# A change to a kernel

A Trainium2 kernel in Tile. Each change is traced through the code before it is run; then its result is given, and at the end why.

## The inputs

From the reference program:

~~~python
D_MODEL = 2048
BATCH = 1
SEQ = 256
DEPTH = 1
ATTN_HEADS = 8
HEAD_DIM = 128
ATTN_WIDTH = ATTN_HEADS * HEAD_DIM
CONV_WIDTH = D_MODEL // 2
CONV_K = 3
MOBA_BLOCK = 256
MOBA_TOP_K = 3
QUERY_CHUNK = 64
D_FF = 4 * D_MODEL
PLE_DIM = 256
RMS_EPS = 1e-6
IN_SIZES = (ATTN_WIDTH, ATTN_WIDTH, ATTN_WIDTH, CONV_WIDTH, CONV_WIDTH, CONV_WIDTH, D_MODEL, D_MODEL)
IN_COLS = sum(IN_SIZES)
kernel_name = 'hybrid_moba_shortconv_block'
_drawn_inputs = setup_inputs
def setup_inputs(seed: int = 0) -> dict:
    key = jax.random.key(seed)
    ks = jax.random.split(key, 16)
    f32 = jnp.float32
    def nrm(k, shape, scale):
        return jax.random.normal(k, shape, f32) * scale
    def gain(k, shape):
        return 1.0 + 0.05 * jax.random.normal(k, shape, f32)
    return {
        'x': nrm(ks[0], (BATCH, SEQ, D_MODEL), 1.0),
        'p': nrm(ks[1], (DEPTH, BATCH, SEQ, PLE_DIM), 1.0),
        'g_mix': gain(ks[2], (DEPTH, D_MODEL)),
        'w_in': nrm(ks[3], (DEPTH, D_MODEL, IN_COLS), D_MODEL ** -0.5),
        'g_q': gain(ks[4], (DEPTH, HEAD_DIM)),
        'g_k': gain(ks[5], (DEPTH, HEAD_DIM)),
        'w_conv': nrm(ks[6], (DEPTH, CONV_K, CONV_WIDTH), CONV_K ** -0.5),
        'w_attn_out': nrm(ks[7], (DEPTH, ATTN_WIDTH, D_MODEL), ATTN_WIDTH ** -0.5),
        'w_conv_out': nrm(ks[8], (DEPTH, CONV_WIDTH, D_MODEL), CONV_WIDTH ** -0.5),
        'w_o': nrm(ks[9], (DEPTH, D_MODEL, D_MODEL), D_MODEL ** -0.5),
        'g_mlp': gain(ks[10], (DEPTH, D_MODEL)),
        'w_up': nrm(ks[11], (DEPTH, D_MODEL, D_FF), D_MODEL ** -0.5),
        'w_down': nrm(ks[12], (DEPTH, D_FF, D_MODEL), D_FF ** -0.5),
        'g_ple': gain(ks[13], (DEPTH, D_MODEL)),
        'w_ple_gate': nrm(ks[14], (DEPTH, D_MODEL, D_MODEL), D_MODEL ** -0.5),
        'w_ple_proj': nrm(ks[15], (DEPTH, PLE_DIM, D_MODEL), PLE_DIM ** -0.5),
    }
def setup_inputs(seed=0):
    import zlib
    import numpy as np
    out = dict(_drawn_inputs(seed))
    spreads = {}
    factors = {'g_q': 8.0, 'g_k': 8.0, 'g_ple': 23.076}
    for name, (base, spread) in spreads.items():
        noise = np.random.default_rng([zlib.crc32(name.encode()), seed]).standard_normal(out[name].shape)
        drawn = base * np.exp(spread * noise) if base else spread * noise
        out[name] = __import__('jax').numpy.asarray(drawn.astype(out[name].dtype))
    for name, factor in factors.items():
        out[name] = (out[name] * factor).astype(out[name].dtype)
    return out
~~~

## The kernel

This version passes the check below.

~~~python
from contextlib import ExitStack
import concourse.bass as bass
import concourse.tile as tile
from concourse import mybir
from concourse.masks import make_causal_mask, make_identity
from concourse._compat import with_exitstack
F32 = mybir.dt.float32
F32R = mybir.dt.float32r
AF = mybir.ActivationFunctionType
ALU = mybir.AluOpType
AX = mybir.AxisListType
PSUM = bass.MemoryType.PSUM
N_SLOT = 45
P = 128
S = 256
D = 2048
NT = S // P
HEADS = 8
HD = 128
CW = 512
KU = 4
UNIT = 2048
HALF = UNIT // 2
EPS = 1e-6
SCALE = HD ** -0.5
MASKED = -3.0e38
G_MIX, G_MLP, G_PLE, G_Q, G_K, W_CONV = 0, 16, 32, 48, 49, 50
N_VEC = W_CONV + 24
@with_exitstack
def hybrid_block_kernel(ctx: ExitStack, tc: tile.TileContext, ins: dict, out: bass.AP):
    nc = tc.nc
    const = ctx.enter_context(tc.tile_pool(name="const", bufs=1))
    wp = ctx.enter_context(tc.tile_pool(name="wp", bufs=7))
    bp = ctx.enter_context(tc.tile_pool(name="bp", bufs=N_SLOT))
    sm = ctx.enter_context(tc.tile_pool(name="sm", bufs=2))
    pp = ctx.enter_context(tc.tile_pool(name="pp", bufs=1, space=PSUM))
    dram = ctx.enter_context(tc.tile_pool(name="dram", bufs=1, space=bass.MemoryType.DRAM))
    def slot(shape, dtype, name):
        return bp.tile(shape, dtype, tag="slot", name=name)
    banks = {"acc": [0, 1, 2, 3, 4, 5], "tr": [6, 7]}
    def psum(kind, shape, name):
        i = banks[kind].pop(0)
        banks[kind].append(i)
        return pp.tile(shape, F32, tag=f"b{i}", name=name)
    def bank(name):
        return psum("acc", [P, CW], name)
    ordered = [False]
    def inorder(ins):
        return tc.keep_in_program_order(ins) if ordered[0] else ins
    def act(*args, **kw):
        return inorder(nc.scalar.activation(*args, **kw))
    def mm(*args, **kw):
        return inorder(nc.tensor.matmul(*args, **kw))
    def load(*args):
        return inorder(nc.sync.dma_start(*args))
    class vec_ops:
        def __getattr__(self, name):
            return lambda *args, **kw: inorder(getattr(nc.vector, name)(*args, **kw))
    dve = vec_ops()
    vec = const.tile([P, N_VEC], F32, name="vec")
    nc.scalar.dma_start(vec, ins["vec"])
    half = const.tile([P, 8], F32, name="half")
    dve.memset(half, -0.5)
    warm = const.tile([P, 8], F32, name="warm")
    act(warm, half, AF.Copy)
    ident = const.tile([P, P], F32, name="ident")
    make_identity(nc, ident)
    ones = const.tile([P, P], F32, name="ones")
    nc.gpsimd.memset(ones, 1.0)
    mask = const.tile([P, 3, P], F32, name="mask")
    make_causal_mask(nc, mask[:, 0, :], MASKED)
    nc.gpsimd.memset(mask[:, 1, :], 0.0)
    make_causal_mask(nc, mask[:, 2, :], MASKED)
    def col(i):
        return vec[:, i:i + 1]
    def rsqrt_mean(dst, sumsq, n, k):
        dve.tensor_scalar(dst, sumsq, 1.0 / n, EPS, op0=ALU.mult, op1=ALU.add)
        nc.gpsimd.tensor_tensor(dst, dst, half[:, :k], op=ALU.pow)
    def high(hi, src):
        act(hi, src, AF.Copy)
    def low(lo, src, hi):
        dve.tensor_sub(lo, src, hi.bitcast(F32))
    def split(hi, lo, src, gain=None):
        if gain is None:
            act(hi, src, AF.Copy)
            dve.tensor_sub(lo, src, hi.bitcast(F32))
        else:
            act(hi, src, AF.Copy, scale=gain)
            dve.scalar_tensor_tensor(lo, src, gain, hi.bitcast(F32), op0=ALU.mult, op1=ALU.subtract)
    def xsplit(xs, k, src, gain=None, room=None):
        x = slot([P, 2, S], F32R, "x") if room is None else room
        split(x[:, 0, :], x[:, 1, :], src, gain)
        xs[k] = x
    pending = []
    def run_pending(n):
        for _ in range(min(n, len(pending))):
            pending.pop(0)()
    def split_half(raw, step=HALF, between=None):
        hi = wp.tile([P, HALF], F32R, tag="hi", name="w_hi")
        lo = wp.tile([P, HALF], F32R, tag="lo", name="w_lo")
        for i in range(0, HALF, step):
            if between:
                between(i // step)
            split(hi[:, i:i + step], lo[:, i:i + step], raw[:, i:i + step])
        return hi, lo
    def load_unit(w):
        raw = wp.tile([P, UNIT], F32, tag="raw", name="raw", bufs=4)
        load(raw, w)
        return [split_half(raw[:, h * HALF:(h + 1) * HALF]) for h in range(2)]
    def load_half(w):
        raw = wp.tile([P, HALF], F32, tag="raw", name="raw", bufs=4)
        load(raw, w)
        return split_half(raw)
    def load_rows(w):
        raw = wp.tile([P, UNIT], F32, tag="raw", name="raw", bufs=4)
        load(raw.rearrange("p (n f) -> p n f", n=4), w.rearrange("n p f -> p n f"))
        src = raw.rearrange("p (n k m) -> p k n m", n=4, k=KU)
        halves = []
        for h in range(2):
            hi = wp.tile([P, HALF], F32R, tag="hi", name="w_hi")
            lo = wp.tile([P, HALF], F32R, tag="lo", name="w_lo")
            view = [t.rearrange("p (k n m) -> p k n m", n=4, k=2) for t in (hi, lo)]
            for j in range(2):
                split(view[0][:, j], view[1][:, j], src[:, 2 * h + j])
            halves.append((hi, lo))
        return halves
    def rows(units, xs, name, pops=1):
        nu = len(units)
        ps = [bank(f"ps_{name}_{t}") for t in range(NT)]
        for u, unit in enumerate(units):
            wt = unit()
            for j in range(KU):
                k = KU * u + j
                hi, lo = (p[:, (j % 2) * CW:(j % 2 + 1) * CW] for p in wt[j // 2])
                for t in range(NT):
                    xh, xl = (xs[k][:, i, t * P:(t + 1) * P] for i in range(2))
                    mm(ps[t], xh, hi, start=k == 0, stop=False)
                    mm(ps[t], xh, lo, start=False, stop=False)
                    mm(ps[t], xl, hi, start=False, stop=k == KU * nu - 1)
            run_pending(pops)
        return ps
    def qkv(c, loader=load_unit):
        return [lambda u=u: loader(ins["w_qkv"][c, u]) for u in range(4)]
    def tiles(wname, n, us=range(4)):
        w = ins[wname]
        return [lambda u=u: load_rows(w[n:n + 4, :, u * CW:(u + 1) * CW]) for u in us]
    def tile_of(wt, part, i):
        return wt[i // 8][part][:, (i % 8) * P:(i % 8 + 1) * P]
    def cols(wt, xs, name, at=0, nk=16, flush=None, ps=None):
        ps = bank(f"ps_{name}") if ps is None else ps
        def high(k):
            mm(ps, tile_of(wt, 0, at + k), xs[k].rearrange("p a s -> p (a s)"), start=k == 0, stop=k == nk - 1)
        for k in range(nk - 1):
            if k == flush:
                run_pending(len(pending))
            high(k)
        for k in range(nk):
            mm(ps[:, S:], tile_of(wt, 1, at + k), xs[k][:, 0, :], start=False, stop=False)
        high(nk - 1)
        return ps
    def summed(wt, xs, name, at=0, nk=16):
        ps = bank(f"ps_{name}")
        for k in range(nk):
            for part, i in ((0, 0), (0, 1), (1, 0)):
                mm(ps[:, :S], tile_of(wt, part, at + k), xs[k][:, i, :], start=(k, part, i) == (0, 0, 0), stop=k == nk - 1 and part == 1)
        return ps
    def total(dst, ps):
        act(dst, ps[:, S:], AF.Copy)
        dve.tensor_add(dst, ps[:, :S], dst)
    def temp(name):
        return sm.tile([P, S], F32, tag="temp", name=name, bufs=10)
    def square_sum(ss, i, src):
        if i == 0:
            act(ss, src, AF.Square)
        else:
            sq = sm.tile([P, 2, S], F32, tag="sq", name="sq", bufs=1)
            act(sq, src, AF.Square)
            dve.tensor_add(ss, ss, sq)
    def rstd_columns(ss, name):
        ps = psum("tr", [P, NT], f"ps_ss_{name}")
        for t in range(NT):
            for i in range(2):
                mm(ps[:, t:t + 1], ss[:, i, t * P:(t + 1) * P], ones[:, 0:1], start=i == 0, stop=i == 1)
        rstd = const.tile([P, NT], F32, name=f"rstd_{name}")
        rsqrt_mean(rstd, ps, D, NT)
        return rstd
    def rstd_rows(rstd, name):
        diag = slot([P, NT, P], F32, f"diag_{name}")
        for t in range(NT):
            dve.tensor_scalar_mul(diag[:, t, :], ident, rstd[:, t:t + 1])
        ps = psum("tr", [P, S], f"ps_rstd_{name}")
        mm(ps, ones, diag.rearrange("p t s -> p (t s)"), start=True, stop=True)
        row = const.tile([P, S], F32, name=f"rstd_row_{name}")
        act(row, ps, AF.Copy)
        return row
    xT, st0, xraw = {}, {}, {}
    ss0 = slot([P, 2, S], F32, "ss0")
    def load_first(w):
        raw = wp.tile([P, UNIT], F32, tag="raw", name="raw", bufs=4)
        at = len(xraw)
        for i in range(KU):
            load(raw[:, i * CW:(i + 1) * CW], w[:, i * CW:(i + 1) * CW])
            if i % 2 == 0:
                u = at + i // 2
                xraw[u] = slot([P, 2, S], F32, f"x_{u}")
                src = ins["xT"][u].rearrange("p (k s) -> p k s", s=S)
                if u == 0:
                    for k in range(2):
                        load(xraw[u][:, k, :], src[:, k, :])
                else:
                    load(xraw[u], src)
        def split_x(k):
            xsplit(xT, k, xraw[k // 2][:, k % 2, :], col(G_MIX + k))
        return [split_half(raw[:, h * HALF:(h + 1) * HALF], CW, lambda i: split_x(2 * (at + h) + i)) for h in range(2)]
    def x_stats():
        for u in range(8):
            pending.append(lambda u=u: square_sum(ss0, u, xraw[u]))
        pending.append(lambda: st0.update(col=rstd_columns(ss0, "mix")))
        pending.append(lambda: st0.update(row=rstd_rows(st0["col"], "mix")))
    qs, ks, vs = {}, {}, {}
    def tokens(ps, name):
        parts = []
        for t in range(NT):
            raw = slot([P, CW], F32, f"{name}_{t}")
            act(raw, ps[t], AF.Copy, scale=st0["col"][:, t:t + 1])
            parts.append(raw)
        return parts
    def qk_evac(ps, name):
        parts = tokens(ps, name)
        ssq = sm.tile([P, NT, 4], F32, tag="ssqh", name=f"ssq_{name}")
        for t in range(NT):
            junk = sm.tile([P, HD], F32, tag="junk", name="junk", bufs=1)
            for h in range(4):
                act(junk, parts[t][:, h * HD:(h + 1) * HD], AF.Square, accum_out=ssq[:, t, h:h + 1])
        rinv = sm.tile([P, NT, 4, 1], F32, tag="rinvh", name=f"rinv_{name}")
        rsqrt_mean(rinv.rearrange("p t h o -> p (t h o)"), ssq.rearrange("p t h -> p (t h)"), HD, NT * 4)
        for t in range(NT):
            heads = parts[t].rearrange("p (h d) -> p h d", d=HD)
            dve.tensor_mul(heads, heads, rinv[:, t].to_broadcast([P, 4, HD]))
        return parts
    attnT = {}
    def head(h):
        c, o = h // 4, (h % 4) * HD
        st = {}
        def qk_transpose():
            ps = psum("tr", [P, 2, S], f"tr_qk_{h}")
            for i, src in enumerate((qs[c], ks[c])):
                for t in range(NT):
                    nc.tensor.transpose(ps[:, i, t * P:(t + 1) * P], src[t][:, o:o + HD], ident)
            qk = slot([P, 2, S], F32, f"qkT_{h}")
            for i, g in enumerate((G_Q, G_K)):
                act(qk[:, i, :], ps[:, i, :], AF.Copy, scale=col(g))
            st["qk"] = qk
        def scores():
            qk = st["qk"]
            ps = psum("tr", [P, 3, P], f"ps_s_{h}")
            mm(ps[:, 0, :], qk[:, 0, :P], qk[:, 1, :P], start=True, stop=True)
            mm(ps[:, 1:3, :], qk[:, 0, P:], qk[:, 1, :], start=True, stop=True)
            s = slot([P, 3, P], F32, f"s_{h}")
            dve.scalar_tensor_tensor(s, ps, SCALE, mask, op0=ALU.mult, op1=ALU.add)
            nmax = sm.tile([P, NT], F32, tag="nmax", name=f"nmax_{h}")
            den = sm.tile([P, NT], F32, tag="den", name=f"den_{h}")
            for t, part in enumerate((s[:, 0, :], s[:, 1:3, :].rearrange("p a b -> p (a b)"))):
                dve.tensor_reduce(nmax[:, t:t + 1], part, axis=AX.X, op=ALU.max, negate=True)
                act(part, part, AF.Exp, bias=nmax[:, t:t + 1], accum_out=den[:, t:t + 1])
            dve.reciprocal(den, den)
            dve.tensor_scalar_mul(s[:, 0, :], s[:, 0, :], den[:, 0:1])
            dve.tensor_scalar_mul(s[:, 1:3, :], s[:, 1:3, :], den[:, 1:2])
            st["p"] = s
        def p_transpose():
            ps = psum("tr", [P, 3, P], f"tr_p_{h}")
            for i in range(3):
                nc.tensor.transpose(ps[:, i, :], st["p"][:, i, :], ident)
            pT = slot([P, 3, P], F32, f"pT_{h}")
            act(pT, ps, AF.Copy)
            st["pT"] = pT
        def values():
            pT = st["pT"]
            ps = psum("tr", [P, S], f"ps_o_{h}")
            mm(ps, vs[c][0][:, o:o + HD], pT[:, 0:2, :], start=True, stop=False)
            mm(ps[:, P:], vs[c][1][:, o:o + HD], pT[:, 2, :], start=False, stop=True)
            xsplit(attnT, h, ps)
        pending.extend((qk_transpose, scores, p_transpose, values))
    for c in range(2):
        if c == 0:
            ps_q = rows(qkv(0, load_first), xT, "q0")
            x_stats()
            ps_k = rows(qkv(2), xT, "k0", pops=3)
            qs[c], ks[c] = qk_evac(ps_q, "q0"), qk_evac(ps_k, "k0")
        else:
            qs[c] = qk_evac(rows(qkv(1), xT, "q1"), "q1")
            ks[c] = qk_evac(rows(qkv(3), xT, "k1"), "k1")
        vs[c] = tokens(rows(qkv(4 + c), xT, f"v{c}"), f"v{c}")
        for h in range(4 * c, 4 * c + 4):
            head(h)
    w_in = ins["w_in"]
    row0 = st0["row"]
    convT = {}
    for j in range(8):
        cc, cx, cb = temp("cc"), temp("cx"), temp("cb")
        for i, dst in ((1, cc), (2, cx), (0, cb)):
            total(dst, cols(load_unit(w_in[8 * i + j]), xT, f"conv{i}_{j}"))
            dve.tensor_mul(dst, dst, row0)
            run_pending(1)
        u = sm.tile([P, S + 2], F32, tag="u", name=f"u_{j}")
        nc.gpsimd.memset(u[:, 0:2], 0.0)
        dve.tensor_mul(u[:, 2:], cc, cx)
        y = temp("y")
        act(y, u[:, 2:], AF.Copy, scale=col(W_CONV + 16 + j))
        dve.scalar_tensor_tensor(y, u[:, 1:S + 1], col(W_CONV + 8 + j), y, op0=ALU.mult, op1=ALU.add)
        dve.scalar_tensor_tensor(y, u[:, 0:S], col(W_CONV + j), y, op0=ALU.mult, op1=ALU.add)
        dve.tensor_mul(y, y, cb)
        xsplit(convT, j, y)
    def transposed(n, src, done):
        ps = psum("tr", [P, 2, S], f"tr_{n}")
        for i in range(2):
            o = (n + i) % 4 * P
            for t in range(NT):
                nc.tensor.transpose(ps[:, i, t * P:(t + 1) * P], src[t][:, o:o + P], ident)
        done(n, ps)
    mT = {}
    def split_m(n, ps):
        room = wp.tile([P, 2, 2, S], F32R, tag="t", name="x_m", bufs=2) if n < 4 else None
        for i in range(2):
            xsplit(mT, n + i, ps[:, i, :], room=None if room is None else room[:, i])
    for c in range(4):
        gates = []
        for i in range(2):
            ps = rows(tiles("w_in", 24 + 16 * i + 4 * c), xT, f"g{i}_{c}", pops=2)
            g = [slot([P, CW], F32, f"g{i}_{c}_{t}") for t in range(NT)]
            for t in range(NT):
                act(g[t], ps[t], AF.Sigmoid, scale=st0["col"][:, t:t + 1])
            gates.append(g)
        run_pending(len(pending))
        for i, xs in enumerate((attnT, convT)):
            ps = rows(tiles("w_branch", 4 * c, range(2 * i, 2 * i + 2)), xs, f"y{i}_{c}")
            for t in range(NT):
                dve.tensor_mul(gates[i][t], ps[t], gates[i][t])
        for t in range(NT):
            dve.tensor_add(gates[0][t], gates[0][t], gates[1][t])
        for n in (4 * c, 4 * c + 2):
            pending.append(lambda n=n, m=gates[0]: transposed(n, m, split_m))
    r = {}
    def add_to_r(n, src):
        dst = r[n // 2][:, n % 2, :]
        for i in range(2):
            dve.tensor_add(dst, src[:, i * S:(i + 1) * S], dst)
    for u in range(8):
        r[u] = slot([P, 2, S], F32, f"r_{u}")
        load(r[u], ins["xT"][u].rearrange("p (k s) -> p k s", s=S))
    hT = {}
    ss1 = slot([P, 2, S], F32, "ss1")
    r_kept = [dram.tile([P, 2, S], F32, tag=f"r{u}", name=f"r_kept_{u}") for u in range(8)]
    for n in range(16):
        add_to_r(n, cols(load_unit(ins["w_o"][n]), mT, f"o_{n}", flush=12))
        xsplit(hT, n, r[n // 2][:, n % 2, :], col(G_MLP + n))
        if n % 2 == 1:
            square_sum(ss1, n // 2, r[n // 2])
            nc.gpsimd.dma_start(r_kept[n // 2], r[n // 2])
    LEAD = 6
    hP = {}
    row1 = None
    ss2 = slot([P, 2, S], F32, "ss2")
    uT, u_raw, wS, sums, wU, evac = {}, {}, {}, {}, {}, {}
    banks["acc"], banks["tr"] = [4, 5, 6], [2, 3]
    prod = {}
    units = []
    for q in range(4):
        units += [("up", i) for i in range(16 * q + (q > 0), 16 * q + 16 + (q < 3))]
        units += [("dn", (q, n)) for n in range(8, 16)]
    up_at = {i: g for g, (kind, i) in enumerate(units) if kind == "up"}
    NU = len(units)
    units += [("pg", (n, n + 1)) for n in range(0, LEAD, 2)]
    gates = {}
    todo = [(j, x) for j in range(32) for x in range(4)]
    staged = []
    for g in range(NU + 1):
        kind = units[min(g, NU - 1)][0]
        quota = 2 if kind == "dn" or g >= 76 and g % 2 == 0 else 1
        some = []
        while todo and len(some) < quota and up_at[2 * todo[0][0] + 1] + 3 <= g:
            some.append(todo.pop(0))
        staged.append(some)
    assert not todo
    def stages(g):
        return staged[g] if 0 <= g < len(staged) else ()
    def load_halves(raw, gates, h):
        for i, n in enumerate(gates):
            load(raw[:, i * HALF:(i + 1) * HALF], ins["w_ple_gate"][n][:, h * HALF:(h + 1) * HALF])
    def gate_part(n, wt, ks, first):
        ps = gates[n]
        def high_part(k):
            mm(ps, wt[0][:, k % 8 * P:(k % 8 + 1) * P], hP[k].rearrange("p a s -> p (a s)"), start=first and k == ks[0], stop=not first and k == ks[-1])
        for k in ks if first else ks[:-1]:
            high_part(k)
        for k in ks:
            mm(ps[:, S:], wt[1][:, k % 8 * P:(k % 8 + 1) * P], hP[k][:, 0, :], start=False, stop=False)
        if not first:
            high_part(ks[-1])
    def load_raw(g):
        if g < len(units):
            kind, i = units[g]
            wU[g] = [wp.tile([P, UNIT], F32, tag="raw", name="raw", bufs=4)]
            if kind == "pg":
                load_halves(wU[g][0], i, 1)
            else:
                load(wU[g][0], ins["w_up"][i] if kind == "up" else ins["w_down"][16 * i[0] + i[1]])
    def half_tiles(name):
        return tuple(wp.tile([P, HALF], F32R, tag=t, name=f"{name}_{t}") for t in ("hi", "lo"))
    def unit_half(g, h):
        if g >= len(units):
            return (lambda: None,) * 2
        raw = wU[g][0][:, h * HALF:(h + 1) * HALF]
        hi, lo = half_tiles("w")
        wU[g].append((hi, lo))
        return lambda: high(hi, raw), lambda: low(lo, raw, hi)
    def load_pair(j):
        q, k = j // 8, 2 * (j % 8)
        raw = wp.tile([P, 4, CW], F32, tag="raw", name="raw_s", bufs=4)
        for i, (n, d) in enumerate(((0, 0), (4, 1), (4, 0), (0, 1))):
            src = ins["w_down"][16 * q + n:16 * q + n + 4, :, (k + d) * P:(k + d + 1) * P]
            load(raw[:, i, :].rearrange("p (n m) -> p n m", n=4), src.rearrange("n p m -> p n m"))
        wS[j] = {"raw": raw}
    def sum_u(j):
        a11, a12, a21, a22 = (u_raw[2 * j + k][:, t * P:(t + 1) * P] for t in range(2) for k in range(2))
        s = slot([P, 4, P], F32, "s_raw")
        dve.tensor_add(s[:, 0, :], a21, a22)
        dve.tensor_sub(s[:, 1, :], s[:, 0, :], a11)
        dve.tensor_sub(s[:, 2, :], a11, a21)
        dve.tensor_sub(s[:, 3, :], a12, s[:, 1, :])
        sums[j] = s
    def keep(w, names, hi, lo):
        for i, name in enumerate(names):
            w[name] = hi[:, i * CW:(i + 1) * CW], lo[:, i * CW:(i + 1) * CW]
    def stage(j, x):
        w = wS[j]
        flat = "p a f -> p (a f)"
        if x == 0:
            if j not in sums:
                sum_u(j)
            hi, lo = half_tiles("b")
            keep(w, ("B11", "B22"), hi, lo)
            s = sums.pop(j)
            sh, sl = (slot([P, 4, P], F32R, f"s_{i}") for i in range(2))
            for i in range(4):
                w[f"S{i + 1}"] = sh[:, i, :], sl[:, i, :]
            return [], [(hi, lo, w["raw"][:, 0:2, :].rearrange(flat)), (sh, sl, s)]
        if x == 1:
            raw = w["raw"]
            t = w["t13"] = wp.tile([P, 2, CW], F32, tag="t", name="t13", bufs=2)
            hi, lo = half_tiles("t13")
            keep(w, ("T1", "T3"), hi, lo)
            return [lambda: dve.tensor_sub(t, raw[:, 0:2, :], raw[:, 2:3, :].to_broadcast([P, 2, CW]))], [(hi, lo, t.rearrange(flat))]
        if x == 2:
            raw, t13 = w["raw"], w["t13"]
            t = w["t24"] = wp.tile([P, 2, CW], F32, tag="t", name="t24", bufs=2)
            hi, lo = (slot([P, CW], F32R, f"b21_{n}") for n in range(2))
            w["B21"] = hi, lo
            return [
                lambda: dve.tensor_add(t[:, 0, :], raw[:, 1, :], t13[:, 0, :]),
                lambda: dve.tensor_sub(t[:, 1, :], t[:, 0, :], raw[:, 3, :]),
            ], [(hi, lo, raw[:, 3, :])]
        hi, lo = half_tiles("t24")
        keep(w, ("T2", "T4"), hi, lo)
        more = [lambda: sum_u(j + 1)] if j + 1 < 32 and 2 * j + 3 in u_raw else []
        return more, [(hi, lo, w["t24"].rearrange(flat))]
    def make_stages(some):
        made = [(x, *stage(j, x)) for j, x in some]
        for _, do, _ in made:
            for work in do:
                work()
        splits = [t for x in (0, 2, 3, 1) for y, _, ts in made if y == x for t in ts]
        for hi, _, src in splits:
            high(hi, src)
        for hi, lo, src in splits:
            low(lo, src, hi)
    PRODUCTS = ((("P1", "A11", "B11", 0, 3), ("P3", "S4", "B22", 0, 3)),
                (("P5", "S1", "T1", 0, 3), ("P7", "S3", "T3", 0, 2)),
                (("P7", "S3", "T3", 2, 3), ("P2", "A12", "B21", 0, 3)),
                (("P6", "S2", "T2", 0, 3), ("P4", "A22", "T4", 0, 3)))
    def products(j, x):
        for name, a, b, n0, n1 in PRODUCTS[x]:
            if j == 0 and n0 == 0:
                prod[name] = pp.tile([P, CW], F32, tag=f"b{int(name[1]) - 1}", name=name)
            if a[0] == "A":
                at = slice((int(a[1]) - 1) * P, int(a[1]) * P)
                xs = [uT[2 * j + int(a[2]) - 1][:, h, at] for h in range(2)]
            else:
                xs = wS[j][a]
            for n in range(n0, n1):
                mm(prod[name], xs[n == 2], wS[j][b][n == 1], start=(j, n) == (0, 0), stop=(j, n) == (31, 2))
    def evacuated(ps, name):
        st = slot([P, CW], F32, name)
        act(st, ps, AF.Copy)
        return st
    def up_sum(k, st):
        a = u_raw[k] = temp("a")
        dve.tensor_add(a, st[:, :S], st[:, S:])
        dve.scalar_tensor_tensor(a, a, 0.0, row1, op0=ALU.max, op1=ALU.mult)
    def up_high(k):
        act(u_raw[k], u_raw[k], AF.Square)
        uT[k] = slot([P, 2, S], F32R, "x")
        high(uT[k][:, 0, :], u_raw[k])
    def up_low(k):
        low(uT[k][:, 1, :], u_raw[k], uT[k][:, 0, :])
    def enter_ple(u):
        square_sum(ss2, len(hP), r[u])
        for i in range(2):
            xsplit(hP, 2 * u + i, r[u][:, i, :], col(G_PLE + 2 * u + i))
    def dn_done(q, n, st):
        if q < 3 or n < 14:
            for i in range(2):
                nc.gpsimd.dma_start(r_kept[n // 2][:, n % 2, :], st[:, i * S:(i + 1) * S], accum_op=ALU.add)
        else:
            add_to_r(n, st)
    def end_r(n, ps):
        u = n // 2
        dve.tensor_add(r[u], ps, r[u])
        enter_ple(u)
    def end_products():
        p1 = evacuated(prod["P1"], "p1")
        u2, c11, u3, c12, c21, c22 = (slot([P, CW], F32, n) for n in ("u2", "c11", "u3", "c12", "c21", "c22"))
        dve.tensor_add(u2, prod["P6"], p1)
        dve.tensor_add(c11, prod["P2"], p1)
        dve.tensor_add(u3, prod["P7"], u2)
        dve.tensor_sub(c21, u3, prod["P4"])
        dve.tensor_sub(c12, u2, prod["P5"])
        dve.tensor_sub(c22, u3, prod["P5"])
        dve.tensor_add(c12, c12, prod["P3"])
        banks["acc"], banks["tr"] = [7, 1, 5], [0, 6]
        for n, m in ((0, (c11, c21)), (2, (c11, c21)), (4, (c12, c22)), (6, (c12, c22))):
            pending.append(lambda n=n, m=m: transposed(n, m, end_r))
    def load_r(u):
        r[u] = slot([P, 2, S], F32, f"r_{u}")
        nc.gpsimd.dma_start(r[u], r_kept[u])
    for g in range(2):
        load_raw(g)
        for h in range(2):
            for work in unit_half(g, h):
                work()
    load_raw(2)
    ended = False
    for g in range(len(units)):
        kind, i = units[g]
        ordered[0] = g > 1
        if g == 5:
            banks["acc"] = [7]
        load_raw(g + 3)
        for j, x in stages(g + 2):
            if x == 0:
                load_pair(j)
        if g == 85:
            for u in (0, 1, 2, 3, 7):
                load_r(u)
        if g in (92, 94, 95):
            load_r({92: 4, 94: 5, 95: 6}[g])
        if kind == "pg":
            banks["acc"] = [[7, 5], [1, 3], [4, 2]][i[0] // 2]
        else:
            xs = hT if kind == "up" else {k: uT[16 * i[0] + k] for k in range(16)}
            ps = cols(wU[g][1:], xs, f"{kind}_{g}")
        if g == 0:
            rstd1 = rstd_columns(ss1, "mlp")
        if g == 1:
            row1 = rstd_rows(rstd1, "mlp")
        done = [n for n in range(g) if n in evac] if g > 1 else []
        ups = [units[n][1] for n in done if units[n][0] == "up"]
        on_act, on_dve = unit_half(g + 2, 0)
        on_act()
        for n in done:
            if units[n][0] == "up":
                up_sum(units[n][1], evac.pop(n))
        on_dve()
        for k in ups:
            up_high(k)
        for k in ups:
            up_low(k)
        for n in done:
            if units[n][0] == "dn":
                dn_done(*units[n][1], evac.pop(n))
        for u in {94: (4,), 95: (5,), 96: (7, 6)}.get(g, ()):
            enter_ple(u)
        if kind == "pg":
            for n, wt in zip(i, wU[g][1:]):
                gates[n] = bank(f"ps_pg_{n}")
                gate_part(n, wt, range(8, 16), True)
                if n > 0:
                    run_pending(1)
        make_stages(stages(g))
        for work in unit_half(g + 2, 1):
            work()
        if kind != "pg":
            evac[g] = evacuated(ps, kind)
        if kind == "up" and i == 63:
            up_sum(i, evac.pop(g))
            up_high(i)
            up_low(i)
        for j, x in stages(g - 1):
            products(j, x)
        if not ended and prod and not any(staged[g:]):
            ended = True
            end_products()
    ordered[0] = False
    banks["acc"] = [7, 5, 1, 3, 4, 2]
    praw = slot([P, 2, S], F32, "p")
    load(praw, ins["pT"].rearrange("p (k s) -> p k s", s=S))
    pT = {}
    for k in range(2):
        xsplit(pT, k, praw[:, k, :])
    def finish(n, gate, proj):
        y = temp(f"o_{n}")
        if n < 15:
            total(y, gate)
            dve.tensor_mul(y, y, row2)
        else:
            dve.tensor_mul(y, gate[:, :S], row2)
        act(y, y, AF.Sigmoid)
        if n < 15:
            z = temp(f"proj_{n}")
            if n < 4:
                dve.tensor_add(z, proj[:, :S], proj[:, S:])
            else:
                total(z, proj)
        else:
            z = proj[:, :S]
        dve.tensor_mul(y, z, y)
        dve.tensor_add(y, y, r[n // 2][:, n % 2, :])
        load(out[n * P:(n + 1) * P, :], y)
    ready, projs = [], {}
    for n in range(16):
        if n == 0:
            wproj = load_half(ins["w_ple_proj"][0])
            for m in range(4):
                projs[m] = evacuated(cols([wproj], pT, f"proj_{m}", at=2 * m, nk=2, ps=psum("tr", [P, CW], f"ps_proj_{m}")), "proj")
        elif n % 4 == 0:
            wproj = load_half(ins["w_ple_proj"][n // 4])
        if n < LEAD:
            if n % 2 == 0:
                raw = wp.tile([P, UNIT], F32, tag="raw", name="raw", bufs=4)
                load_halves(raw, (n, n + 1), 0)
            gate = gates[n]
            gate_part(n, split_half(raw[:, n % 2 * HALF:(n % 2 + 1) * HALF]), range(8), False)
        else:
            gate = (cols if n < 15 else summed)(load_unit(ins["w_ple_gate"][n]), hP, f"pg_{n}")
        if n < 4:
            proj = projs[n]
        else:
            proj = (cols if n < 15 else summed)([wproj], pT, f"proj_{n}", at=2 * (n % 4), nk=2)
        ready.append((n, gate, proj))
        if n == 0:
            rstd2 = rstd_columns(ss2, "ple")
            continue
        if n == 1:
            row2 = rstd_rows(rstd2, "ple")
        for args in ready:
            finish(*args)
        ready = []
def _chunks(w):
    import numpy as _np
    k, n = w.shape
    w = w.reshape(k // (KU * P), KU, P, n // CW, CW).transpose(3, 0, 2, 1, 4)
    return _np.ascontiguousarray(w).reshape(n // CW, k // (KU * P), P, UNIT)
def _tiles(w):
    import numpy as _np
    k, n = w.shape
    w = w.reshape(k // D, 16, P, n // P, P).transpose(0, 3, 2, 1, 4)
    return _np.ascontiguousarray(w).reshape(-1, P, UNIT)
def kernel(**inputs):
    import numpy as _np
    import concourse.bacc as _bacc
    from concourse.bass_utils import run_bass_kernel_spmd as _run
    a = {k: _np.asarray(v) for k, v in inputs.items()}
    def pairs(v):
        t = v.T.reshape(-1, 2, P, S).transpose(0, 2, 1, 3)
        return _np.ascontiguousarray(t).reshape(-1, P, 2 * S)
    lay = {"xT": pairs(a["x"][0]), "pT": pairs(a["p"][0, 0])[0]}
    rows = [a[k][0].reshape(-1, P) for k in ("g_mix", "g_mlp", "g_ple", "g_q", "g_k", "w_conv")]
    lay["vec"] = _np.ascontiguousarray(_np.concatenate(rows, axis=0).T)
    w_in = a["w_in"][0]
    lay["w_qkv"] = _chunks(w_in[:, :3 * HEADS * HD])
    lay["w_in"] = _tiles(w_in[:, 3 * HEADS * HD:])
    lay["w_branch"] = _tiles(_np.concatenate([a["w_attn_out"][0], a["w_conv_out"][0]], axis=0))
    for k in ("w_o", "w_up", "w_down", "w_ple_gate"):
        lay[k] = _tiles(a[k][0])
    w = a["w_ple_proj"][0].reshape(2, P, 4, 4, P).transpose(2, 1, 3, 0, 4)
    lay["w_ple_proj"] = _np.ascontiguousarray(w).reshape(4, P, HALF)
    nc = _bacc.Bacc("TRN2", target_bir_lowering=False, num_devices=1)
    ins = {
        k: nc.dram_tensor(f"in_{k}_dram", v.shape, mybir.dt.from_np(v.dtype), kind="ExternalInput").ap()
        for k, v in lay.items()
    }
    out = nc.dram_tensor("out_dram", (D, S), F32, kind="ExternalOutput").ap()
    with tile.TileContext(nc) as tc:
        hybrid_block_kernel(tc, ins, out)
    r = _run(nc, [{f"in_{k}_dram": v for k, v in lay.items()}], core_ids=[0])
    return _np.ascontiguousarray(r.results[0]["out_dram"].T).reshape(1, S, D)
~~~

## The check

Each version is built for the chip and then run in the instruction-level simulator with its race detector on. The run must end, and the outputs must be finite and agree with the reference within bounds. A version can fail by a data race, a semaphore race, a deadlock, NaN or inf, wrong values, a read of memory that it has not written, or a refusal by the build. The simulator fills memory that was never written with NaN and refuses most reads of bytes that still belong to an earlier tile. Tile gives a tile its slot at its first write; tiles of one tag take their slots in the order in which the code first writes them, while other ready work may be reordered; a deadlock over slots is found when the kernel is built.

## Change 1, to the kernel above

~~~diff
--- before.py
+++ after.py
@@ -6,6 +6,7 @@
 from concourse._compat import with_exitstack
 F32 = mybir.dt.float32
 F32R = mybir.dt.float32r
+BF16 = mybir.dt.bfloat16
 AF = mybir.ActivationFunctionType
 ALU = mybir.AluOpType
 AX = mybir.AxisListType
@@ -59,6 +60,11 @@
     dve = vec_ops()
     vec = const.tile([P, N_VEC], F32, name="vec")
     nc.scalar.dma_start(vec, ins["vec"])
+    zero = const.tile([P, CW], BF16, name="zero")
+    dve.memset(zero, 0.0)
+    idle = psum("tr", [P, CW], "idle")
+    for _ in range(9):
+        mm(idle, zero[:, :P], zero, start=True, stop=True)
     half = const.tile([P, 8], F32, name="half")
     dve.memset(half, -0.5)
     warm = const.tile([P, 8], F32, name="warm")
@@ -195,28 +201,71 @@
         return row
     xT, st0, xraw = {}, {}, {}
     ss0 = slot([P, 2, S], F32, "ss0")
-    def load_first(w):
-        raw = wp.tile([P, UNIT], F32, tag="raw", name="raw", bufs=4)
-        at = len(xraw)
-        for i in range(KU):
-            load(raw[:, i * CW:(i + 1) * CW], w[:, i * CW:(i + 1) * CW])
-            if i % 2 == 0:
-                u = at + i // 2
-                xraw[u] = slot([P, 2, S], F32, f"x_{u}")
-                src = ins["xT"][u].rearrange("p (k s) -> p k s", s=S)
-                if u == 0:
-                    for k in range(2):
-                        load(xraw[u][:, k, :], src[:, k, :])
-                else:
-                    load(xraw[u], src)
-        def split_x(k):
-            xsplit(xT, k, xraw[k // 2][:, k % 2, :], col(G_MIX + k))
-        return [split_half(raw[:, h * HALF:(h + 1) * HALF], CW, lambda i: split_x(2 * (at + h) + i)) for h in range(2)]
-    def x_stats():
-        for u in range(8):
-            pending.append(lambda u=u: square_sum(ss0, u, xraw[u]))
-        pending.append(lambda: st0.update(col=rstd_columns(ss0, "mix")))
+    def load_x(u, k=None):
+        if u not in xraw:
+            xraw[u] = slot([P, 2, S], F32, f"x_{u}")
+        src = ins["xT"][u].rearrange("p (k s) -> p k s", s=S)
+        if k is None:
+            load(xraw[u], src)
+        else:
+            load(xraw[u][:, k, :], src[:, k, :])
+    def first_chunks(chunks, names):
+        ps = [[bank(f"ps_{name}_{t}") for t in range(NT)] for name in names]
+        wt, raw = {}, {}
+        ordered[0] = True
+        def load_w(k, c):
+            raw[k, c] = slot([P, CW], F32, "raw_first")
+            load(raw[k, c], ins["w_qkv"][chunks[c], k // KU][:, k % KU * CW:(k % KU + 1) * CW])
+        def product(c, k):
+            hi, lo = (p[:, k % 2 * CW:(k % 2 + 1) * CW] for p in wt[c, k // 2])
+            for i, w in ((0, hi), (0, lo), (1, hi)):
+                for t in range(NT):
+                    mm(ps[c][t], xT[k][:, i, t * P:(t + 1) * P], w, start=k == 0 and (i, w) == (0, hi), stop=k == 15 and i == 1)
+        def parts(c, k):
+            if k % 2 == 0:
+                wt[c, k // 2] = tuple(wp.tile([P, HALF], F32R, tag=n, name=f"w_{n}") for n in ("hi", "lo"))
+            return [p[:, k % 2 * CW:(k % 2 + 1) * CW] for p in wt[c, k // 2]]
+        def load_k(k):
+            if k == 0:
+                load_w(0, 0)
+                load_x(0, 0)
+                load_w(0, 1)
+                load_w(0, 2)
+                load_x(0, 1)
+            elif k < 16:
+                for c in range(3):
+                    load_w(k, c)
+                if k % 2 == 1 and k < 15:
+                    load_x(k // 2 + 1)
+        for k in range(4):
+            load_k(k)
+        for k in range(16):
+            load_k(k + 4)
+            src, gain = xraw[k // 2][:, k % 2, :], col(G_MIX + k)
+            x = xT[k] = slot([P, 2, S], F32R, "x")
+            w = [parts(c, k) for c in range(3)]
+            if k < 4:
+                high(w[0][0], raw[k, 0])
+                dve.tensor_scalar(x[:, 0, :], src, gain, None, op0=ALU.mult)
+                low(w[0][1], raw[k, 0], w[0][0])
+                dve.scalar_tensor_tensor(x[:, 1, :], src, gain, x[:, 0, :].bitcast(F32), op0=ALU.mult, op1=ALU.subtract)
+            else:
+                split(x[:, 0, :], x[:, 1, :], src, gain)
+            for c in range(k < 4, 3):
+                split(w[c][0], w[c][1], raw[k, c])
+            if k % 2 == 1:
+                square_sum(ss0, k // 2, xraw[k // 2])
+            if k < 12:
+                for c in range(3):
+                    product(c, k)
+        for c in range(3):
+            for k in range(12, 16):
+                product(c, k)
+            if c == 0:
+                st0["col"] = rstd_columns(ss0, "mix")
+        ordered[0] = False
         pending.append(lambda: st0.update(row=rstd_rows(st0["col"], "mix")))
+        return ps
     qs, ks, vs = {}, {}, {}
     def tokens(ps, name):
         parts = []
@@ -283,14 +332,13 @@
         pending.extend((qk_transpose, scores, p_transpose, values))
     for c in range(2):
         if c == 0:
-            ps_q = rows(qkv(0, load_first), xT, "q0")
-            x_stats()
-            ps_k = rows(qkv(2), xT, "k0", pops=3)
+            ps_q, ps_k, ps_v = first_chunks((0, 2, 4), ("q0", "k0", "v0"))
             qs[c], ks[c] = qk_evac(ps_q, "q0"), qk_evac(ps_k, "k0")
+            vs[c] = tokens(ps_v, "v0")
         else:
             qs[c] = qk_evac(rows(qkv(1), xT, "q1"), "q1")
             ks[c] = qk_evac(rows(qkv(3), xT, "k1"), "k1")
-        vs[c] = tokens(rows(qkv(4 + c), xT, f"v{c}"), f"v{c}")
+            vs[c] = tokens(rows(qkv(5), xT, "v1"), "v1")
         for h in range(4 * c, 4 * c + 4):
             head(h)
     w_in = ins["w_in"]
~~~

### Trace

1. Hunks in order.
 - `BF16` is named.
 - A const tile `zero` (bf16 [128,512]) is memset, and nine matmuls write a PSUM tile `idle` taken from `banks["tr"]` (bank 6).
 - `load_first` and `x_stats` go. `load_x` and `first_chunks` come, using tag `slot` (45 × 2 KiB), wp tags `hi`/`lo` (7 each), acc banks 0-5, a tr bank for `rstd_columns`, and `ordered[0]` switched on and off.
 - The c = 0 branch takes q, k and v from one call. `vs` moves into both branches, with `qkv(5)` for c = 1.

2. SBUF grows by 1024 bytes per partition. Does it still fit?
 - wp: hi 7×4096 = 28672, lo 28672, raw 4×8192 = 32768, t 2×4096 = 8192; sum 98304.
 - bp: 45×2048 = 92160.
 - sm, padded to 32: temp 10240, sq 2048, ssqh 64, junk 512, rinvh 64, u 2×1056 = 2112, nmax 64, den 64; sum 15168.
 - const: vec 320, half 32, warm 32, ident 512, ones 512, mask 1536, three rstd 96, three rows 3072, zero 1024; sum 7136.
 - Total 212768. The Trainium skill's SBUF page gives 224 KiB less 16 KiB scratch, about 208 KiB = 212992. The sum fits by a narrow margin; a small hidden reservation would matter, and none is printed.

3. Are the warm-up matmuls legal? `zero[:, :P]` is 128×128 bf16 and the moving operand is 128×512 bf16. The output is 512 fp32, one bank. `dve.memset(zero, 0.0)` writes every byte read. `idle` is never read. The next b6 tile is the `ps_rstd_mix` of `rstd_rows`, since the tr list runs 6 (idle), 7 (`ps_ss_mix`), 6. That tile starts its bank with `start=True`, so nothing left there is added. Tile orders the write after the earlier one.

4. Are all inputs loaded before being read? `load_k(0)` loads w(0,0..2) and both halves of x_0. `load_k(1)` loads x_1, 3 loads x_2, 13 loads x_7, and 15 loads none. The pair u is first read at k = 2u: x_1 at k = 2, x_7 at k = 14. `load_k(k + 4)` with k + 4 ≥ 16 does nothing. Weight rows use `k // KU` and `k % KU * CW`, so k = 15 is unit 3, columns 1536-2047. This agrees with `_chunks`.

5. Can slots run out under the forced order? At step k, raw tiles k..k+4 hold at most 15 slots. xT grows to 16, about four xraw tiles are alive, and ss0 takes one: 36 at the most pessimistic count, below 45. After the region the raw and xraw tiles are freed, and q, k, v take six. No load has to wait for a later consumer.

6. Can the seven hi/lo buffers deadlock? Each even k makes three pairs.
 - k = 0 and k = 2 use six. At k = 4 the first takes the seventh, and the second needs the tile of (c=0, pair 0). Its last readers are `product(0, 1)`, issued at k = 1, earlier on TensorE.
 - Middle, k = 10: pair 5 reuses tiles of pairs 2 and 3, whose products came at k ≤ 7.
 - The end is the suspicious place, because `if k < 12` stops the products. Pairs 6 and 7 (k = 12 and 14) then hold six tiles with no reader issued until after the loop. Pairs 4 and 5 have their readers by k = 11, so six unconsumed tiles fit in seven buffers. Splits at k = 15 write into pair 7 and need no new tile. The count closes it.

7. Do the accumulations stay right? Six groups are open in six distinct banks, so `first_mm` clears no neighbour. For k = 0 the start test is `(i, w) == (0, hi)`: hi matches by identity; lo is an access pattern on a different tile, so it should compare unequal; i = 1 fails on the integer. Thus start occurs once per bank. Stop occurs at k = 15, i = 1. Each c sees k = 0..11 and then 12..15, so all sixteen rows enter exactly once. The three terms match the old `rows`.

8. Do the early splits compute the same thing? For k < 4, `dve.tensor_scalar(x[:, 0, :], src, gain, None, op0=ALU.mult)` takes a [P,1] fp32 scalar from `vec`, has SBUF operands and writes F32R. The low part subtracts the very stored high part. Weight c = 0 is done by `high` and `low`, while `range(k < 4, 3)` starts at 1, so no weight is skipped. For k ≥ 4 it starts at 0. `high` and `low` are the outer helpers, defined earlier.

9. Statistics: `square_sum(ss0, k // 2, ...)` runs at odd k, index 0 writing ss0 first. Index 7 runs at k = 15, before `rstd_columns`. That call sets `st0["col"]` before any `tokens` reads it. `half` and `ones` are written earlier. The row value stays pending as first entry, and `rows(qkv(1))` pops it in its first unit, well before `row0 = st0["row"]`.

10. Is there a cycle through `rstd_columns` inside the ordered region? Its matmuls wait for the last square on ScalarE and add on VectorE, both issued before. Inside the region nothing on those engines waits for the c = 1 or c = 2 products of k = 12 to 15. Its VectorE and GpSimd follow-ups wait only on work already issued. No cycle closes.

11. Chunks and banks afterwards: (0, 2, 4) are q0, k0 and v0; else uses 1, 3, 5, as before. Six acc pops return the list to its start, so q1 takes banks 0 and 1 after q0's evacuation. The shifted tr parity swaps banks 6 and 7 for later temporaries, until the lists are reassigned; bank tags keep ordering by tile.

12. The riskiest accesses are the hi/lo buffers at k = 14, closed by six unconsumed tiles against `bufs=7`, and the space total, closed by 212768 against about 208 KiB. The narrow space margin is the remaining doubt. The forecast is a pass.

Verdict before the run: it passes the check (chance of passing: 83 in 100).

### Result

The version passed the check. It also gave the right result on a Trainium2 chip.

## Why change 1 passed

A near version deadlocked:

~~~text
DeadlockException: Deadlock detected!
Tile u_2_1861 (needed by I-1862, InstMemset from kernel.py::351) is waiting for a slot of tag 'u' of pool 'sm' (bufs=2); all of that tag's slots are held by u_0_1511, u_1_1683.
[cut]
~~~

From that version to this one:

~~~diff
--- before.py
+++ after.py
@@ -226,5 +226,5 @@
                 wt[c, k // 2] = tuple(wp.tile([P, HALF], F32R, tag=n, name=f"w_{n}") for n in ("hi", "lo"))
             return [p[:, k % 2 * CW:(k % 2 + 1) * CW] for p in wt[c, k // 2]]
-        for k in range(16):
+        def load_k(k):
             if k == 0:
                 load_w(0, 0)
@@ -233,10 +233,13 @@
                 load_w(0, 2)
                 load_x(0, 1)
-            else:
+            elif k < 16:
                 for c in range(3):
                     load_w(k, c)
                 if k % 2 == 1 and k < 15:
                     load_x(k // 2 + 1)
+        for k in range(4):
+            load_k(k)
         for k in range(16):
+            load_k(k + 4)
             src, gain = xraw[k // 2][:, k % 2, :], col(G_MIX + k)
             x = xT[k] = slot([P, 2, S], F32R, "x")
~~~

The riskiest place is tag `slot`, with `N_SLOT = 45` buffers. The code keeps it safe by loading four k ahead: `for k in range(4):` and then `load_k(k + 4)`. Before the first `xT[0]` write, `load_k(0)` to `load_k(4)` fill 15 raw tiles plus x_0, x_1 and x_2, which is 18.

In the near version the first `for k in range(16):` issued every load before any split: 48 raw tiles and 8 x tiles, 56 in all. Tiles of one tag are first written in code order, so `xT[0]` had to wait behind the 56th. The first raw tile is freed only after `low(w[0][1], raw[k, 0], w[0][0])`, which `ordered[0] = True` keeps on the vector engine behind the `tensor_scalar` that writes `x[:, 0, :]`. No slot could come free, so loads beyond the 45th waited on a split that waited on them.

The printed part of the message names only `u_2`, waiting behind `u_0` and `u_1` of tag `u`. That is likely the downstream symptom: the gpsimd memset of `u` is not in the ordered region, so it can run ahead until its two buffers are held by tiles whose readers never come. The slot pair is not named in the printed part.

The deciding rule, first writes in tag order, is a stated Tile rule; the counts come from the code. The near version produced no program for a chip.

The trace in hindsight. The forecast was right. Step 5 decided it: at most 15 raw tiles, 16 of xT, four x tiles and ss0 make 36 against 45, and the recount agrees. Step 6 also holds: seven hi/lo buffers against six unread tiles at the end. The space total in step 2 recounts to 212768. Step 2 left a hidden reservation open and step 7 guessed that lo "should compare unequal" to hi; the build and the correct chip result settle both for this kernel.

To carry over. When loads are hoisted ahead of their consumers in a kept program order, count the tiles of the shared tag first written before the first consumer's own tile of that tag, and compare with `bufs`. A deadlock message may name a different tag.
